# A change to a kernel

A Trainium2 kernel in Tile. Each change is traced through the code before it is run; then its result is given, and at the end why.

## The inputs

From the reference program:

~~~python
D_MODEL = 1024
BATCH = 1
SEQ = 1024
DEPTH = 1
GRID_W = 64
CTX_LEN = 256
CONV_DIM = 512
CONV_WIDTH = 31
MLSTM_HEADS = 4
MLSTM_HEAD_DIM = 128
MLSTM_DIM = MLSTM_HEADS * MLSTM_HEAD_DIM
MIX_DIM = CONV_DIM + MLSTM_DIM
N_GATES = 2 * 2 * MLSTM_HEADS
Q_OFF = 2 * CONV_DIM
K_OFF = Q_OFF + MLSTM_DIM
V_OFF = K_OFF + MLSTM_DIM
O_OFF = V_OFF + MLSTM_DIM
G_OFF = O_OFF + MLSTM_DIM
IN_DIM = G_OFF + N_GATES
K_SCALE = MLSTM_HEAD_DIM ** -0.5
CHUNK = 64
D_FF = 2816
FFN_CONV_WIDTH = 3
N_MOD = 6
EPS = 1e-6
kernel_name = 'hybrid_conformer_mlstm_prefix_block'
_drawn_inputs = setup_inputs
def setup_inputs(seed: int = 0) -> dict:
    key = jax.random.key(seed)
    ks = jax.random.split(key, 20)
    def nrm(k, shape, std):
        return std * jax.random.normal(k, shape, jnp.float32)
    x = nrm(ks[0], (BATCH, SEQ, D_MODEL), 1.0)
    c = nrm(ks[1], (BATCH, D_MODEL), 1.0)
    ctx = nrm(ks[2], (BATCH, CTX_LEN, D_MODEL), 1.0)
    c_ctx = nrm(ks[3], (D_MODEL,), 1.0)
    w_ada = nrm(ks[4], (DEPTH, D_MODEL, N_MOD * D_MODEL), 0.5 * D_MODEL ** -0.5)
    b_ada = nrm(ks[5], (DEPTH, N_MOD * D_MODEL), 0.02)
    norm_g = 1.0 + nrm(ks[6], (DEPTH, 4, D_MODEL), 0.02)
    w_in = nrm(ks[7], (DEPTH, D_MODEL, IN_DIM), D_MODEL ** -0.5)
    f_bias = jnp.linspace(3.0, 6.0, MLSTM_HEADS, dtype=jnp.float32) + nrm(ks[8], (DEPTH, 2, 1, MLSTM_HEADS), 0.1)
    i_bias = nrm(ks[9], (DEPTH, 2, 1, MLSTM_HEADS), 0.1)
    b_gates = jnp.concatenate([i_bias, f_bias], axis=2).reshape(DEPTH, N_GATES)
    conv_w = nrm(ks[10], (DEPTH, CONV_WIDTH, CONV_DIM), CONV_WIDTH ** -0.5)
    conv_b = nrm(ks[11], (DEPTH, CONV_DIM), 0.02)
    conv_ln_g = 1.0 + nrm(ks[12], (DEPTH, CONV_DIM), 0.02)
    conv_ln_b = nrm(ks[13], (DEPTH, CONV_DIM), 0.02)
    mlstm_norm_g = 1.0 + nrm(ks[14], (DEPTH, MLSTM_DIM), 0.02)
    w_out = nrm(ks[15], (DEPTH, MIX_DIM, D_MODEL), MIX_DIM ** -0.5)
    w_up = nrm(ks[16], (DEPTH, D_MODEL, 2 * D_FF), D_MODEL ** -0.5)
    ffn_conv_w = nrm(ks[17], (DEPTH, FFN_CONV_WIDTH, D_FF), FFN_CONV_WIDTH ** -0.5)
    ffn_conv_b = nrm(ks[18], (DEPTH, D_FF), 0.02)
    w_down = nrm(ks[19], (DEPTH, D_FF, D_MODEL), D_FF ** -0.5)
    return {'x': x, 'c': c, 'ctx': ctx, 'c_ctx': c_ctx, 'w_ada': w_ada, 'b_ada': b_ada,
            'norm_g': norm_g, 'w_in': w_in, 'b_gates': b_gates, 'conv_w': conv_w,
            'conv_b': conv_b, 'conv_ln_g': conv_ln_g, 'conv_ln_b': conv_ln_b,
            'mlstm_norm_g': mlstm_norm_g, 'w_out': w_out, 'w_up': w_up,
            'ffn_conv_w': ffn_conv_w, 'ffn_conv_b': ffn_conv_b, 'w_down': w_down}
def setup_inputs(seed=0):
    import zlib
    import numpy as np
    out = dict(_drawn_inputs(seed))
    spreads = {}
    factors = {'norm_g': 3.256,
     'conv_b': 6.336,
     'conv_ln_g': 8.0,
     'conv_ln_b': 8.0,
     'mlstm_norm_g': 8.0,
     'ffn_conv_b': 8.0}
    for name, (base, spread) in spreads.items():
        noise = np.random.default_rng([zlib.crc32(name.encode()), seed]).standard_normal(out[name].shape)
        drawn = base * np.exp(spread * noise) if base else spread * noise
        out[name] = jnp.asarray(drawn.astype(out[name].dtype))
    for name, factor in factors.items():
        out[name] = (out[name] * factor).astype(out[name].dtype)
    return out
~~~

## The kernel

This version passes the check below.

~~~python
from contextlib import ExitStack, contextmanager
import concourse.bass as bass
import concourse.tile as tile
from concourse import mybir
from concourse.masks import make_identity
from concourse._compat import with_exitstack
F32 = mybir.dt.float32
F32R = mybir.dt.float32r
AF = mybir.ActivationFunctionType
ALU = mybir.AluOpType
P = 128
D = 1024
KT = D // P
NX = 1024
NC = 256
DFF = 2816
NFF = DFF // P
HD = 128
NH = 4
EPS = 1e-6
K_SCALE = HD ** -0.5
CW = 31
W = 64
NS = 308
@with_exitstack
def hybrid_block(ctx: ExitStack, tc: tile.TileContext, x, cx, cc, small, gb, w_ada,
                 wblk, wva, wvb, w_out, w_up, w_down, out):
    nc = tc.nc
    act, dve, pool, pe, sp = nc.scalar, nc.vector, nc.gpsimd, nc.tensor, nc.sync
    ctx.enter_context(tc.manual_schedule(engines={mybir.EngineType.SP}))
    const = ctx.enter_context(tc.tile_pool(name="const", bufs=1))
    s16 = ctx.enter_context(tc.tile_pool(name="s16", bufs=6))
    wp = ctx.enter_context(tc.tile_pool(name="wp", bufs=11))
    rawp = ctx.enter_context(tc.tile_pool(name="rawp", bufs=3))
    t4 = ctx.enter_context(tc.tile_pool(name="t4", bufs=10))
    sm = ctx.enter_context(tc.tile_pool(name="sm", bufs=2))
    mm = ctx.enter_context(tc.tile_pool(name="mm", bufs=4, space=bass.MemoryType.PSUM))
    tp = ctx.enter_context(tc.tile_pool(name="tp", bufs=4, space=bass.MemoryType.PSUM))
    dr = ctx.enter_context(tc.tile_pool(name="dr", bufs=1, space=bass.MemoryType.DRAM))
    def S16(dt=F32):
        return s16.tile([P, 4096], dt, tag="s16", name="s16")
    def WT(n=1024, dt=F32R):
        return wp.tile([P, n], dt, tag="w", name="w")
    def RAW(n=1024):
        return rawp.tile([P, n], F32, tag="raw", name="raw")
    def T4(dt=F32, n=1024):
        return t4.tile([P, n], dt, tag="t4", name="t4")
    def MM():
        return mm.tile([P, 512], F32, tag="mm", name="mm")
    def TP():
        return tp.tile([P, 512], F32, tag="tp", name="tp")
    def H2(n=512):
        return sm.tile([P, 512], F32, tag="h2", name="h2", bufs=8)[:, 0:n]
    def SM(n, tag, p=P, dt=F32, bufs=None):
        return sm.tile([p, n], dt, tag=tag, name=tag, bufs=bufs)
    @contextmanager
    def prio(off):
        save = tc.cur_priority
        tc.cur_priority = save + off
        yield
        tc.cur_priority = save
    ident = const.tile([P, P], F32, name="ident")
    make_identity(nc, ident)
    ones = const.tile([P, P], F32, name="ones")
    pool.memset(ones, 1.0)
    eps = const.tile([P, 1], F32, name="eps")
    pool.memset(eps, EPS)
    zero = const.tile([P, 1], F32, name="zero")
    pool.memset(zero, 0.0)
    mhalf = const.tile([P, 4], F32, name="mhalf")
    pool.memset(mhalf, -0.5)
    tri = []
    for d in range(2):
        m = const.tile([P, P], F32, name=f"tri{d}")
        pool.memset(m, 1.0)
        sgn = 1 if d == 0 else -1
        pool.affine_select(out=m, in_=m, pattern=[[sgn, P]], compare_op=ALU.is_ge, fill=0.0,
                           base=0, channel_multiplier=-sgn)
        tri.append(m)
    sml = const.tile([P, NS], F32, name="sml")
    sp.dma_start(sml, small)
    b_ada = sml[:, 0:48].rearrange("p (c k) -> p c k", k=KT)
    norm_g = sml[:, 48:80].rearrange("p (c k) -> p c k", k=KT)
    conv_b, ln_g, ln_b, hn_g = sml[:, 80:84], sml[:, 84:88], sml[:, 88:92], sml[:, 92:96]
    conv_w = sml[:, 96:220].rearrange("p (j t) -> p j t", t=CW)
    fw = sml[:, 220:286].rearrange("p (f t) -> p f t", t=3)
    fb = sml[:, 286:308]
    def split(raw, n=1024, eng=None):
        hi, lo = WT(n), WT(n)
        act.activation(out=hi, in_=raw, func=AF.Copy)
        (eng or pool).tensor_tensor(out=lo, in0=raw, in1=hi.bitcast(F32), op=ALU.subtract)
        return hi, lo
    def rsqrt_pow(out, v, n, tag, scale=1.0):
        w = SM(n, tag + "w")
        dve.tensor_scalar(out=w, in0=v, scalar1=scale, scalar2=EPS, op0=ALU.mult, op1=ALU.add)
        pool.tensor_tensor(out=out, in0=w, in1=mhalf[:, 0:n], op=ALU.pow)
    def run(g):
        for _ in g:
            pass
    def mm_block(o, w, hi, lo, ks=range(KT)):
        for k in ks:
            pe.matmul(o, w[0][:, k], hi[:, k], start=(k == 0), stop=False)
            pe.matmul(o, w[0][:, k], lo[:, k], start=False, stop=False)
            yield
        for k in ks:
            pe.matmul(o, w[1][:, k], hi[:, k], start=False, stop=(k == KT - 1))
            if k % 2:
                yield
    def load_raw(i):
        r = RAW()
        sp.dma_start(r, wblk[i])
        return r
    def split_blk(r, eng=None):
        hi, lo = split(r, eng=eng)
        return hi.rearrange("p (k n) -> p k n", k=8), lo.rearrange("p (k n) -> p k n", k=8)
    def load_blk(i):
        return split_blk(load_raw(i))
    xT = [S16().rearrange("p (k n) -> p k n", n=NX) for _ in range(2)]
    hT = []
    for hf in range(2):
        hi, lo = S16(F32R), S16(F32R)
        hT.append((hi.rearrange("p (k n) -> p k n", k=8), lo.rearrange("p (k n) -> p k n", k=8)))
    ss = SM(8, "ssx")
    rst = SM(8, "rstx")
    xt = {}
    AB = const.tile([P, 4, 8], F32, name="AB")
    mod = const.tile([P, 2, 6, 8], F32, name="mod")
    b1 = const.tile([P, 8], F32, name="b1")
    b4 = const.tile([P, 8], F32, name="b4")
    dve.tensor_scalar(out=b1, in0=b_ada[:, 1], scalar1=1.0, scalar2=None, op0=ALU.add)
    dve.tensor_scalar(out=b4, in0=b_ada[:, 4], scalar1=1.0, scalar2=None, op0=ALU.add)
    def x_load(hf):
        for t in range(4 * hf, 4 * hf + 4):
            xt[t] = T4()
            sp.dma_start(xt[t], x[t * P:(t + 1) * P, :])
    def x_norm(t):
        junk = hT[1][1][:, 2 * (t % 4):2 * (t % 4) + 2, :]
        act.activation(out=junk, in_=xt[t].rearrange("p (k n) -> p k n", k=2), func=AF.Square, accum_out=ss[:, t:t + 1])
        rsqrt_pow(rst[:, t:t + 1], ss[:, t:t + 1], 1, f"x{t % 2}", 1.0 / D)
        dve.tensor_scalar(out=xt[t], in0=xt[t], scalar1=rst[:, t:t + 1], scalar2=None, op0=ALU.mult)
    def x_pair(pr, PS):
        for q in range(4):
            ps = PS()
            for kk in range(2):
                for t in range(2):
                    pe.transpose(ps[:, kk * 256 + t * P:kk * 256 + (t + 1) * P],
                                 xt[2 * pr + t][:, (2 * q + kk) * P:(2 * q + kk + 1) * P], ident)
            dst = xT[q // 2][:, 2 * q % 4:2 * q % 4 + 2, pr * 256:(pr + 1) * 256]
            src = ps.rearrange("p (k n) -> p k n", k=2)
            if q % 2:
                dve.tensor_copy(out=dst, in_=src)
            else:
                act.copy(out=dst, in_=src)
    def silu_rows(dst, w, eng=None):
        sp.dma_start(dst[0:1, :], cc[w:w + 1, :])
        for hf in range(2):
            ps = TP()
            pe.matmul(ps, ones[0:1, :], dst[0:1, hf * 512:(hf + 1) * 512], start=True, stop=True)
            act.activation(out=dst[:, hf * 512:(hf + 1) * 512], in_=ps, func=AF.Silu)
    def mod_sum(r, s, w, ch, k):
        dve.scalar_tensor_tensor(out=r, in0=r, scalar=1.0, in1=s, op0=ALU.mult, op1=ALU.mult,
                                 accum_out=mod[:, w, ch, k:k + 1])
    def scale_shift(w, ch, A, B, g, ks=slice(0, KT)):
        one = b1 if ch == 0 else b4
        dve.tensor_tensor(out=A[:, ks], in0=mod[:, w, ch + 1, ks], in1=one[:, ks], op=ALU.add)
        dve.tensor_tensor(out=A[:, ks], in0=A[:, ks], in1=g[:, ks], op=ALU.mult)
        dve.tensor_tensor(out=B[:, ks], in0=mod[:, w, ch, ks], in1=b_ada[:, ch, ks], op=ALU.add)
    ada_raw = {}
    def mod_load(k):
        for ch in (1, 0):
            a = WT(1024, F32) if k < 2 else T4()
            sp.dma_start(a, w_ada[ch * KT + k])
            ada_raw[k, ch] = a
    def mod_k(k):
        for ch in (1, 0):
            mod_sum(ada_raw[k, ch], sx, 0, ch, k)
        scale_shift(0, 0, AB[:, 0], AB[:, 2], norm_g[:, 0], slice(k, k + 1))
    def mod_apply(k, hf):
        hi, lo = hT[hf]
        tmp = H2()
        src = xT[k // 4][:, k % 4, hf * 512:(hf + 1) * 512]
        if k >= 6 and hf:
            dve.tensor_scalar(out=tmp, in0=src, scalar1=AB[:, 0, k:k + 1], scalar2=AB[:, 2, k:k + 1], op0=ALU.mult,
                              op1=ALU.add)
            dve.tensor_copy(out=hi[:, k, :], in_=tmp)
        else:
            act.activation(out=tmp, in_=src, func=AF.Identity, scale=AB[:, 0, k:k + 1], bias=AB[:, 2, k:k + 1])
            act.activation(out=hi[:, k, :], in_=tmp, func=AF.Copy)
        (dve if k >= 6 and hf else pool).tensor_tensor(out=lo[:, k, :], in0=tmp, in1=hi[:, k, :].bitcast(F32),
                                                       op=ALU.subtract)
    u = {}
    def glu_evac(j, hf, pg, pa):
        sig = H2()
        act.activation(out=sig, in_=pg, func=AF.Sigmoid)
        dve.tensor_tensor(out=u[j][:, hf * 512:(hf + 1) * 512], in0=pa, in1=sig, op=ALU.mult)
    def conv(j):
        uv = u[j].rearrange("p (r c) -> p r c", c=W)
        act.activation(out=accf[:, j], in_=u[j], func=AF.Identity, scale=conv_w[:, j, 15:16],
                       bias=conv_b[:, j:j + 1])
        for t in range(CW):
            o = t - 15
            if o == 0:
                continue
            lo, hi = max(0, -o), min(W, W - o)
            dst = acc[:, j, :, lo:hi]
            dve.scalar_tensor_tensor(out=dst, in0=uv[:, :, lo + o:hi + o], scalar=conv_w[:, j, t:t + 1],
                                     in1=dst, op0=ALU.mult, op1=ALU.add)
    AB2 = const.tile([P, 2, 8], F32, name="AB2")
    Gt = {}
    def ada_stream(jobs):
        for w, ch, done in jobs:
            s = ada_rows(w)
            for k in range(KT):
                r = RAW()
                sp.dma_start(r, w_ada[ch * KT + k])
                mod_sum(r, s, w, ch, k)
                yield
            if done:
                done()
    rows = {}
    def ada_rows(w):
        if w not in rows:
            rows[w] = T4()
            silu_rows(rows[w], w)
        return rows[w]
    def gate_row(ch, g):
        gc = SM(8, "gcl", bufs=1)
        dve.tensor_tensor(out=gc, in0=mod[:, 0, ch], in1=b_ada[:, ch], op=ALU.add)
        dve.tensor_tensor(out=gc, in0=gc, in1=norm_g[:, g], op=ALU.mult)
        dg = RAW()
        for k in range(KT):
            act.mul(out=dg[:, k * P:(k + 1) * P], in_=ident, mul=gc[:, k:k + 1])
        G = SM(1024, "G", bufs=1)
        for hf in range(2):
            cs = slice(hf * 512, (hf + 1) * 512)
            ps = TP()
            pe.matmul(ps, ones, dg[:, cs], start=True, stop=True)
            act.copy(out=G[:, cs], in_=ps)
        Gt[ch] = G
    ada_g = ada_stream(((1, 1, None), (1, 0, lambda: scale_shift(1, 0, AB[:, 1], AB[:, 3], norm_g[:, 0])),
                        (0, 4, None), (0, 3, lambda: scale_shift(0, 3, AB2[:, 0], AB2[:, 1], norm_g[:, 2])),
                        (0, 2, None)))
    def ada_step(n):
        for _ in range(n):
            next(ada_g, None)
    def ctx_prepare():
        nonlocal hcT
        ct = [T4() for _ in range(2)]
        for t in range(2):
            sp.dma_start(ct[t], cx[t * P:(t + 1) * P, :])
        ssc = SM(2, "ssc")
        rsc = SM(2, "rsc")
        for t in range(2):
            junk = RAW()
            act.activation(out=junk, in_=ct[t], func=AF.Square, accum_out=ssc[:, t:t + 1])
        rsqrt_pow(rsc, ssc, 2, "c", 1.0 / D)
        for t in range(2):
            dve.tensor_scalar(out=ct[t], in0=ct[t], scalar1=rsc[:, t:t + 1], scalar2=None, op0=ALU.mult)
        hcT = S16(F32R).rearrange("p (w k n) -> p w k n", w=2, k=8)
        for k2 in range(4):
            ps = TP()
            for kk in range(2):
                for t in range(2):
                    pe.transpose(ps[:, kk * 256 + t * P:kk * 256 + (t + 1) * P],
                                 ct[t][:, (2 * k2 + kk) * P:(2 * k2 + kk + 1) * P], ident)
            tmp = H2()
            for kk in range(2):
                k = 2 * k2 + kk
                dve.tensor_scalar(out=tmp[:, kk * 256:(kk + 1) * 256], in0=ps[:, kk * 256:(kk + 1) * 256],
                                  scalar1=AB[:, 1, k:k + 1], scalar2=AB[:, 3, k:k + 1], op0=ALU.mult, op1=ALU.add)
            hi, lo = hcT[:, 0, 2 * k2:2 * k2 + 2, :], hcT[:, 1, 2 * k2:2 * k2 + 2, :]
            tv = tmp.rearrange("p (k n) -> p k n", k=2)
            act.activation(out=hi, in_=tv, func=AF.Copy)
            dve.tensor_tensor(out=lo, in0=tv, in1=hi.bitcast(F32), op=ALU.subtract)
    hcT = None
    acc = accf = None
    def load_pair(j):
        raws = load_raw(2 * j), load_raw(2 * j + 1)
        return split_blk(raws[0]), split_blk(raws[1])
    def v_split(pas):
        n = 256 + 16 * pas
        wv = wvb if pas else wva
        pieces = []
        for (k0, k1) in ((0, 3), (3, 6), (6, 8)) if pas else ((0, 4), (4, 8)):
            r = RAW()
            c = (k1 - k0) * n
            sp.dma_start(r[:, 0:c], wv[:, k0 * n:k1 * n])
            hi, lo = WT(), WT()
            act.activation(out=hi[:, 0:c], in_=r[:, 0:c], func=AF.Copy)
            pool.tensor_tensor(out=lo[:, 0:c], in0=r[:, 0:c], in1=hi[:, 0:c].bitcast(F32), op=ALU.subtract)
            for k in range(k0, k1):
                s = slice((k - k0) * n, (k - k0 + 1) * n)
                pieces.append((hi[:, s], lo[:, s]))
        return pieces
    def glu0(j, k, hfs=(0, 1)):
        for hf in hfs:
            hi, lo = hT[hf]
            for q in range(2):
                run(mm_block(ps0[j, hf][q], wg[j][q], hi, lo, (k,)))
    ET = mybir.EngineType
    wg = {}
    ps0 = {}
    with tc.manual_schedule(engines={ET.SP}):
        sx = SM(1024, "G", bufs=1)
        rows[0] = sx
        silu_rows(sx, 0)
        x_load(0)
        mod_load(0)
        raws = load_raw(0), load_raw(1)
        x_load(1)
        x_norm(0)
        x_norm(1)
        x_pair(0, TP)
        x_norm(2)
        x_norm(3)
        x_pair(1, MM)
        mod_k(0)
        wg[0] = split_blk(raws[0], dve), split_blk(raws[1], dve)
        mod_apply(0, 0)
        raws = load_raw(2), load_raw(3)
        x_norm(4)
        x_norm(5)
        x_pair(2, TP)
        for hf in range(2):
            ps0[0, hf] = MM(), MM()
        glu0(0, 0, (0,))
        x_norm(6)
        x_norm(7)
        x_pair(3, TP)
        for k in range(1, KT):
            mod_load(k)
        mod_apply(0, 1)
        glu0(0, 0, (1,))
        wg[1] = split_blk(raws[0], dve), split_blk(raws[1], dve)
        for hf in range(2):
            ps0[1, hf] = TP(), TP()
        for k in range(1, KT):
            mod_k(k)
            mod_apply(k, 0)
            mod_apply(k, 1)
            glu0(0, k)
            if k == 1:
                glu0(1, 0)
            glu0(1, k)
        nxt_w = load_pair(2)
    for j in range(2):
        u[j] = T4()
        for hf in range(2):
            glu_evac(j, hf, *ps0[j, hf])
    acc = S16().rearrange("p (j r c) -> p j r c", j=4, c=W)
    accf = acc.rearrange("p j r c -> p j (r c)")
    vw = None
    with prio(100000):
        conv(0)
        conv(1)
    for j in range(2, 4):
        (wgl, wa), nxt_w = nxt_w, None
        if j < 3:
            nxt_w = load_pair(j + 1)
        else:
            vw = v_split(1)
        ada_step(8)
        u[j] = T4()
        for hf in range(2):
            hi, lo = hT[hf]
            pg, pa = MM(), MM()
            for q, w in ((pg, wgl), (pa, wa)):
                run(mm_block(q, w, hi, lo))
            glu_evac(j, hf, pg, pa)
        with prio(100000):
            conv(j)
    vx = {}
    vc = T4(F32, 8 * 129).rearrange("p (c h n) -> p c h n", c=2, h=NH)
    pool.memset(vc[:, :, :, 128:129], 1.0)
    gIF = H2(320).rearrange("p (y n) -> p y n", y=2)
    pool.memset(gIF, 0.0)
    gt = H2()
    gx = gt[:, 0:256].rearrange("p (y n) -> p y n", y=2)
    sp.dma_start(gx, gb.partition_broadcast(P))
    def gcols(t):
        st = 72 if t < 2 else 62
        return gIF[:, :, t:t + 2 * st].rearrange("p y (d e) -> p y d e", d=2)[:, :, :, 0:31:10]
    def gcol(d, h, c):
        return h * 10 + 2 + c if d == 0 else 64 + h * 10 + (c if c >= 0 else 10 + c)
    def hslice(t):
        if t < 2:
            return hcT[:, 0, :, t * P:(t + 1) * P], hcT[:, 1, :, t * P:(t + 1) * P]
        t -= 2
        hi, lo = hT[t // 4]
        s = slice((t % 4) * P, (t % 4 + 1) * P)
        return hi[:, :, s], lo[:, :, s]
    def vpass(pas, pieces):
        n = 256 + 16 * pas
        for h in (2 * pas, 2 * pas + 1):
            if h in vx:
                continue
            vx[h] = WT(8 * 129, F32).rearrange("p (c n) -> p c n", n=129)
            pool.memset(vx[h][:, :, 128:129], 1.0)
        for i, t in enumerate((2, 3, 4, 5, 6, 7, 8, 9, 0, 1)):
            if pas and i == 5:
                ctx_prepare()
            hi, lo = hslice(t)
            ps = MM()
            for k in range(KT):
                yield
                w = pieces[k]
                o = ps[:, 0:n]
                pe.matmul(o, hi[:, k], w[0], start=(k == 0), stop=False)
                pe.matmul(o, hi[:, k], w[1], start=False, stop=False)
                pe.matmul(o, lo[:, k], w[0], start=False, stop=(k == KT - 1))
            for h2 in range(2):
                h = 2 * pas + h2
                dst = vc[:, t, h, 0:128] if t < 2 else vx[h][:, t - 2, 0:128]
                act.copy(out=dst, in_=ps[:, h2 * 128:(h2 + 1) * 128])
            if pas:
                gv = ps[:, 256:272].rearrange("p (d y h) -> p d y h", d=2, y=2)
                dve.tensor_copy(out=gcols(t), in_=gv.rearrange("p d y h -> p y d h"))
    Rd = dr.tile([2, 40, P], F32, name="Rd")
    G128 = lambda n: const.tile([P, P], F32, name=n)
    ccol, ecol, wcol, thr, dec = (G128(n) for n in ("ccol", "ecol", "wcol", "thr", "dec"))
    def gates():
        gt2 = H2()
        dve.tensor_tensor(out=gx, in0=gIF[:, :, 0:P], in1=gx, op=ALU.add)
        gi, xf = gx[:, 0], gx[:, 1]
        ax = gt[:, 256:384]
        act.activation(out=ax, in_=xf, func=AF.Abs)
        act.activation(out=ax, in_=ax, func=AF.Exp, scale=-1.0)
        u1 = gt[:, 384:512]
        dve.tensor_scalar(out=u1, in0=ax, scalar1=1.0, scalar2=None, op0=ALU.add)
        dve.scalar_tensor_tensor(out=ax, in0=u1, scalar=-1.0, in1=ax, op0=ALU.add, op1=ALU.subtract)
        act.activation(out=u1, in_=u1, func=AF.Ln)
        dve.scalar_tensor_tensor(out=xf, in0=xf, scalar=0.0, in1=ax, op0=ALU.min, op1=ALU.add)
        dve.tensor_tensor(out=xf, in0=xf, in1=u1, op=ALU.subtract)
        yield
        yield
        ps = TP()
        for d in range(2):
            pe.matmul(ps[:, d * 64:(d + 1) * 64], tri[d], xf[:, d * 64:(d + 1) * 64], start=True, stop=True)
        pe.matmul(ps[0:1, 128:256], ones[:, 0:1], xf, start=True, stop=True)
        for d in range(2):
            dve.tensor_scalar(out=tri[d], in0=tri[d], scalar1=2e30, scalar2=-1e30, op0=ALU.mult, op1=ALU.add)
        bS = ax
        dve.tensor_copy(out=bS, in_=ps[:, 0:P])
        row = H2()[0:1, :]
        bl, ml, mo, mi = (row[:, n * P:(n + 1) * P] for n in range(4))
        dve.tensor_copy(out=bl, in_=ps[0:1, P:2 * P])
        dve.tensor_tensor(out=ccol, in0=gi, in1=bS, op=ALU.subtract)
        yield
        ps = TP()
        pe.transpose(ps[:, 0:P], ccol, ident)
        cT = u1
        dve.tensor_copy(out=cT, in_=ps[:, 0:P])
        M = gt2[:, 0:P]
        pool.memset(M, 0.0)
        dve.tensor_tensor_scan(out=M[0:40], data0=cT[0:40], data1=cT[0:40], initial=-3e38, op0=ALU.max, op1=ALU.max)
        dve.tensor_tensor_scan(out=M[64:104][:, ::-1], data0=cT[64:104][:, ::-1], data1=cT[64:104][:, ::-1],
                               initial=-3e38, op0=ALU.max, op1=ALU.max)
        sc = SM(4, "gsc", bufs=1)
        def last(dst, src):
            dve.tensor_copy(out=dst[0:64], in_=src[0:64, 127:128])
            dve.tensor_copy(out=dst[64:128], in_=src[64:128, 0:1])
        last(sc[:, 0:1], M)
        yield
        pe.transpose(ps[0:1, P:2 * P], sc[:, 0:1], ident)
        dve.tensor_copy(out=ml, in_=ps[0:1, P:2 * P])
        dve.memset(row[:, 2 * P:4 * P], 0.0)
        for h in range(NH):
            a = slice(h * 10, h * 10 + 10)
            dve.tensor_tensor_scan(out=mo[:, a], data0=ml[:, a], data1=bl[:, a], initial=0.0, op0=ALU.max, op1=ALU.add)
            a = slice(64 + h * 10, 64 + h * 10 + 10)
            dve.tensor_tensor_scan(out=mo[:, a][:, ::-1], data0=ml[:, a][:, ::-1], data1=bl[:, a][:, ::-1],
                                   initial=0.0, op0=ALU.max, op1=ALU.add)
        hc = lambda r, o: r[:, o:o + 40].rearrange("p (h c) -> p h c", h=NH)
        dve.tensor_copy(out=hc(mi, 0)[:, :, 1:10], in_=hc(mo, 0)[:, :, 0:9])
        dve.tensor_copy(out=hc(mi, 64)[:, :, 0:9], in_=hc(mo, 64)[:, :, 1:10])
        yield
        ps = TP()
        pe.matmul(ps[:, 0:1], mi, ones[0:1, 0:1], start=True, stop=True)
        mic = sc[:, 1:2]
        dve.tensor_copy(out=mic, in_=ps[:, 0:1])
        R, Wr = M, gt2[:, P:2 * P]
        dve.tensor_scalar(out=R, in0=M, scalar1=mic, scalar2=-1.0, op0=ALU.max, op1=ALU.mult)
        last(sc[:, 2:3], R)
        act.activation(out=Wr, in_=R, func=AF.Exp, bias=mic)
        eT = cT
        act.activation(out=eT, in_=cT, func=AF.Exp, bias=sc[:, 2:3])
        for d in range(2):
            sp.dma_start(Rd[d], R[64 * d:64 * d + 40])
        last(sc[:, 3:4], Wr)
        db = gi
        dve.tensor_copy(out=db, in_=sc[:, 3:4].to_broadcast((P, P)))
        pe.transpose(ps[:, 0:P], Wr, ident)
        pe.transpose(ps[:, P:2 * P], eT, ident)
        pe.transpose(ps[:, 2 * P:3 * P], R, ident)
        pe.matmul(ps[:, 3 * P:4 * P], db, ident, start=True, stop=True)
        dve.tensor_copy(out=wcol, in_=ps[:, 0:P])
        dve.tensor_copy(out=ecol, in_=ps[:, P:2 * P])
        dve.tensor_tensor(out=thr, in0=ps[:, 2 * P:3 * P], in1=bS, op=ALU.subtract)
        act.activation(out=thr, in_=thr, func=AF.Exp)
        dve.tensor_copy(out=dec, in_=ps[:, 3 * P:4 * P])
    def weave(a, b, ra, rb):
        live = [True, True]
        while live[0] or live[1]:
            for i, (g, r) in enumerate(((a, ra), (b, rb))):
                for _ in range(r):
                    if live[i] and next(g, StopIteration) is StopIteration:
                        live[i] = False
    ada_step(3)
    for _ in vpass(1, vw):
        pass
    vw = v_split(0)
    ada_step(3)
    for h in range(2):
        vx[h] = WT(8 * 129, F32).rearrange("p (c n) -> p c n", n=129)
        pool.memset(vx[h][:, :, 128:129], 1.0)
    order = [8, 12, 9, 10, 11, 13, 14, 15, 16, 17, 18, 19]
    ahead = {8: load_blk(8)}
    weave(vpass(0, vw), gates(), 12, 1)
    def proj(i, evac):
        w = ahead.pop(i)
        n = order.index(i) + 1
        if n < len(order):
            ahead[order[n]] = load_blk(order[n])
        ada_step(3)
        for hf in range(2):
            hi, lo = hT[hf]
            ps = MM()
            yield from mm_block(ps, w, hi, lo)
            evac(hf, ps)
        return w
    kT = [T4() for _ in range(NH)]
    C0 = WT(8 * 129, F32).rearrange("p (h d n) -> p h d n", h=NH, d=2)
    kTc = {}
    def project_k(h):
        def ek(hf, ps):
            act.activation(out=kT[h][:, hf * 512:(hf + 1) * 512], in_=ps, func=AF.Copy, scale=K_SCALE)
        w = yield from proj(8 + h, ek)
        ps = MM()
        yield from mm_block(ps[:, 0:256], w, hcT[:, 0], hcT[:, 1])
        kTc[h] = H2(256)
        act.activation(out=kTc[h], in_=ps[:, 0:256], func=AF.Copy, scale=K_SCALE)
    def upd(kw, v, cprev, decay, dst):
        ps = TP()
        pe.matmul(ps[:, 0:129], kw, v, start=True, stop=True)
        if cprev is None:
            dve.tensor_copy(out=dst, in_=ps[:, 0:129])
        else:
            dve.scalar_tensor_tensor(out=dst, in0=cprev, scalar=decay, in1=ps[:, 0:129], op0=ALU.mult, op1=ALU.add)
    def kscaled(src, n, t0, d, h):
        kw = H2(n * P)
        dve.tensor_tensor(out=kw.rearrange("p (t e) -> p t e", t=n), in0=src.rearrange("p (t e) -> p t e", t=n),
                          in1=ecol[:, gcol(d, h, t0):gcol(d, h, t0) + n].unsqueeze(2).to_broadcast((P, n, P)),
                          op=ALU.mult)
        return kw
    def ctx_state(h):
        ps = TP()
        for t in range(2):
            pe.transpose(ps[:, t * P:(t + 1) * P], kTc[h][:, t * P:(t + 1) * P], ident)
            yield
        for d, (a, b) in ((0, (0, 1)), (1, (1, 0))):
            kw = kscaled(ps[:, 0:256], 2, -2, d, h)
            yield
            upd(kw[:, a * P:(a + 1) * P], vc[:, a, h, :], None, None, C0[:, h, d])
            yield
            upd(kw[:, b * P:(b + 1) * P], vc[:, b, h, :], C0[:, h, d], dec[:, gcol(d, h, b - 2):gcol(d, h, b - 2) + 1], C0[:, h, d])
    def project_q(h):
        qT = T4()
        def eq(hf, ps):
            act.copy(out=qT[:, hf * 512:(hf + 1) * 512], in_=ps)
        yield from proj(12 + h, eq)
        qs[h] = qT
    def mlstm_head(h):
        qT = qs[h]
        Dt = []
        for d in range(2):
            r = T4()
            r0 = h * 10 + 2 * (1 - d)
            sp.dma_start(r.rearrange("p (c n) -> p c n", n=P), Rd[d, r0:r0 + 8, :].partition_broadcast(P))
            for c in range(8):
                s = slice(c * P, (c + 1) * P)
                dve.scalar_tensor_tensor(out=r[:, s], in0=r[:, s], scalar=ccol[:, gcol(d, h, c):gcol(d, h, c) + 1],
                                         in1=tri[d], op0=ALU.add, op1=ALU.min)
            act.activation(out=r, in_=r, func=AF.Exp)
            Dt.append(r)
        kw = {}
        for g in range(2):
            ps = TP()
            for t in range(4):
                pe.transpose(ps[:, t * P:(t + 1) * P], kT[h][:, (4 * g + t) * P:(4 * g + t + 1) * P], ident)
                yield
            for d in range(2):
                kw[d, g] = kscaled(ps, 4, 4 * g, d, h)
        Cs = [WT(8 * 129, F32).rearrange("p (c d n) -> p c d n", c=4, d=2) for _ in range(2)]
        def centry(d, c):
            return Cs[c // 4][:, c % 4, d]
        act.copy(out=centry(0, 0), in_=C0[:, h, 0])
        act.copy(out=centry(1, 7), in_=C0[:, h, 1])
        for i in range(7):
            for d in range(2):
                c = i if d == 0 else 7 - i
                nx = c + 1 if d == 0 else c - 1
                upd(kw[d, c // 4][:, (c % 4) * P:(c % 4 + 1) * P], vx[h][:, c, :], centry(d, c),
                    dec[:, gcol(d, h, c):gcol(d, h, c) + 1], centry(d, nx))
                yield
        st = SM(48, "st").rearrange("p (c s) -> p c s", s=6)
        mv = SM(16, "mv").rearrange("p (c s) -> p c s", s=2)
        for g in range(2):
            hh = H2().rearrange("p (c n) -> p c n", n=P)
            s_ps = TP()
            for t in range(4):
                s = slice((4 * g + t) * P, (4 * g + t + 1) * P)
                pe.matmul(s_ps[:, t * P:(t + 1) * P], kT[h][:, s], qT[:, s], start=True, stop=True)
                yield
            for d in range(2):
                p = Dt[d][:, g * 512:(g + 1) * 512]
                dve.tensor_tensor(out=p, in0=s_ps, in1=p, op=ALU.mult)
            for t in range(4):
                if t == 2 and pend and hn is not None:
                    yield from tails()
                c = 4 * g + t
                cs = slice(c * P, (c + 1) * P)
                pv, pc = TP(), TP()
                nv = pv[:, 0:258].rearrange("p (d n) -> p d n", d=2)
                nc_ = pc[:, 0:258].rearrange("p (d n) -> p d n", d=2)
                pe.matmul(pc[:, 0:258], qT[:, cs], Cs[c // 4][:, c % 4].rearrange("p d n -> p (d n)"),
                          start=True, stop=True)
                yield
                for d in range(2):
                    pe.matmul(nv[:, d], Dt[d][:, cs], vx[h][:, c, :], start=True, stop=True)
                    yield
                gc = gcol(0, h, c)
                gs = slice(gc, gc + 63, 62)
                dn = SM(4, "dn")
                rr, rw = dn[:, 0:2], dn[:, 2:4]
                one = lambda v: v[:, :, 128:129].rearrange("p d o -> p (d o)")
                dve.tensor_tensor(out=rr, in0=one(nc_), in1=wcol[:, gs], op=ALU.mult)
                dve.tensor_tensor(out=rr, in0=one(nv), in1=rr, op=ALU.add)
                dve.scalar_tensor_tensor(out=rw, in0=rr, scalar=-1.0, in1=rr, op0=ALU.mult, op1=ALU.max)
                dve.tensor_tensor(out=rr, in0=rw, in1=thr[:, gs], op=ALU.max)
                dve.reciprocal(out=rr, in_=rr)
                dve.tensor_tensor(out=rw, in0=rr, in1=wcol[:, gs], op=ALU.mult)
                act.mul(out=hh[:, t], in_=nv[:, 0, 0:128], mul=rr[:, 0:1])
                for src, w in ((nv[:, 1], rr[:, 1:2]), (nc_[:, 0], rw[:, 0:1]), (nc_[:, 1], rw[:, 1:2])):
                    dve.scalar_tensor_tensor(out=hh[:, t], in0=src[:, 0:128], scalar=w, in1=hh[:, t],
                                             op0=ALU.mult, op1=ALU.add)
                dve.bn_stats(out=st[:, c], in_=hh[:, t])
                dve.bn_aggr(out=mv[:, c], in_=st[:, c])
            pend.append((h, g, hh, mv))
    def head_tail(h, g, hh, mv):
        rs = SM(4, "hrs")
        rsqrt_pow(rs, mv[:, 4 * g:4 * g + 4, 1], 4, "h")
        ps = TP()
        for t in range(4):
            dve.tensor_scalar(out=hh[:, t], in0=hh[:, t], scalar1=mv[:, 4 * g + t, 0:1], scalar2=rs[:, t:t + 1],
                              op0=ALU.subtract, op1=ALU.mult)
        for t in range(4):
            yield
            pe.transpose(ps[:, t * P:(t + 1) * P], hh[:, t], ident)
        dst = hn[:, h, g * 512:(g + 1) * 512]
        if (h, g) in sigs:
            dve.scalar_tensor_tensor(out=dst, in0=ps, scalar=hn_g[:, h:h + 1], in1=sigs[h, g], op0=ALU.mult,
                                     op1=ALU.mult)
        else:
            act.mul(out=dst, in_=ps, mul=hn_g[:, h:h + 1])
            hn_done.add((h, g))
    def tails():
        while pend:
            yield from head_tail(*pend.pop(0))
    hn = None
    pend, sigs, hn_done = [], {}, set()
    def project_o(j):
        def eo(hf, ps):
            sg = H2()
            act.activation(out=sg, in_=ps, func=AF.Sigmoid)
            if (j, hf) in hn_done:
                d = hn[:, j, hf * 512:(hf + 1) * 512]
                dve.tensor_tensor(out=d, in0=d, in1=sg, op=ALU.mult)
            else:
                sigs[j, hf] = sg
        yield from proj(16 + j, eo)
    uf = accf
    def conv_norm():
        for hf in range(2):
            xh = [T4().rearrange("p (t n) -> p t n", n=512) for _ in range(2)]
            mv = SM(8, "cmv").rearrange("p (t s) -> p t s", s=2)
            st = SM(24, "cst").rearrange("p (t s) -> p t s", s=6)
            for t in range(4):
                ps = TP()
                tok = slice((4 * hf + t) * P, (4 * hf + t + 1) * P)
                for j in range(4):
                    pe.transpose(ps[:, j * P:(j + 1) * P], uf[:, j, tok], ident)
                    yield
                dve.bn_stats(out=st[:, t], in_=ps)
                dve.bn_aggr(out=mv[:, t], in_=st[:, t])
                dve.tensor_scalar(out=xh[t // 2][:, t % 2], in0=ps, scalar1=mv[:, t, 0:1], scalar2=None,
                                  op0=ALU.subtract)
            rs = SM(4, "crs")
            rsqrt_pow(rs, mv[:, :, 1], 4, "h")
            for t in range(4):
                dve.tensor_scalar(out=xh[t // 2][:, t % 2], in0=xh[t // 2][:, t % 2], scalar1=rs[:, t:t + 1],
                                  scalar2=None, op0=ALU.mult)
            for j in range(4):
                ps = TP()
                for t in range(4):
                    pe.transpose(ps[:, t * P:(t + 1) * P], xh[t // 2][:, t % 2, j * P:(j + 1) * P], ident)
                    yield
                act.activation(out=uf[:, j, hf * 512:(hf + 1) * 512], in_=ps, func=AF.Silu,
                               scale=ln_g[:, j:j + 1], bias=ln_b[:, j:j + 1])
        conv_done.append(True)
    qs = {}
    conv_done = []
    def seq(*gens):
        for g in gens:
            yield from g
    def ctx_states(*hs):
        for h in hs:
            while h not in kTc:
                yield
            for _ in range(8):
                yield
            yield from ctx_state(h)
    def heads(*hs):
        for h in hs:
            while h not in qs:
                yield
            yield from mlstm_head(h)
            if h == 2:
                yield from conv_norm()
    mix = []
    wo = {0: [], 1: []}
    wo_ps = {}
    x1d = dr.tile([NX, D], F32, name="x1d")
    ssy = const.tile([P, 8, 2], F32, name="ssy")
    def mix_split(ks):
        for hf in range(2):
            if len(mix) < 2:
                mix.append(tuple(S16(F32R).rearrange("p (k n) -> p k n", k=8) for _ in range(2)))
            hi, lo = mix[hf]
            s = slice(hf * 512, (hf + 1) * 512)
            for k in ks:
                src = uf[:, k, s] if k < 4 else hn[:, k - 4, s]
                act.activation(out=hi[:, k], in_=src, func=AF.Copy)
                dve.tensor_tensor(out=lo[:, k], in0=src, in1=hi[:, k].bitcast(F32), op=ALU.subtract)
    def wo_load(c, kk):
        r = RAW()
        sp.dma_start(r.rearrange("p (k n) -> p k n", k=2),
                     w_out[2 * kk * P:(2 * kk + 2) * P, c * 512:(c + 1) * 512].rearrange("(k p) n -> p k n", p=P))
        hi, lo = split(r, eng=dve)
        for k in range(2):
            wo[c].append((hi[:, k * 512:(k + 1) * 512], lo[:, k * 512:(k + 1) * 512]))
    def wo_mm(ps, t, c, k):
        hi, lo = mix[t // 4]
        s = slice((t % 4) * P, (t % 4 + 1) * P)
        w = wo[c][k]
        pe.matmul(ps, hi[:, k, s], w[0], start=(k == 0), stop=False)
        pe.matmul(ps, hi[:, k, s], w[1], start=False, stop=False)
        pe.matmul(ps, lo[:, k, s], w[0], start=False, stop=(k == KT - 1))
    def wo_conv():
        while not conv_done:
            yield
        wo_load(0, 0)
        mix_split(range(4))
        wo_load(0, 1)
        for t in range(4):
            wo_ps[t] = MM()
        for k in range(4):
            for t in range(4):
                wo_mm(wo_ps[t], t, 0, k)
                yield
    run(project_k(0))
    weave(project_q(0), ctx_states(0), 3, 2)
    weave(seq(project_k(1), project_k(2), project_k(3)), seq(heads(0), ctx_states(1, 2, 3)), 3, 2)
    hn = S16().rearrange("p (h n) -> p h n", h=NH)
    weave(seq(*(project_q(h) for h in range(1, NH)), *(project_o(j) for j in range(NH)), wo_conv()),
          seq(heads(1, 2, 3), tails()), 3, 5)
    ada_step(100)
    gate_row(2, 1)
    for kk in (2, 3):
        wo_load(0, kk)
    mix_split(range(4, 8))
    y0 = [T4().rearrange("p (t n) -> p t n", n=512) for _ in range(4)]
    for t in range(8):
        if t < 4:
            ps = wo_ps[t]
        else:
            ps = MM()
        for k in range(4 if t < 4 else 0, KT):
            wo_mm(ps, t, 0, k)
        dve.tensor_tensor(out=y0[t // 2][:, t % 2], in0=ps, in1=Gt[2][:, 0:512], op=ALU.mult)
        junk = H2()
        act.activation(out=junk, in_=ps, func=AF.Square, accum_out=ssy[:, t, 0:1])
    for kk in range(4):
        wo_load(1, kk)
    h2T = {}
    xh = {}
    def out_tile(t):
        xr = T4()
        sp.dma_start(xr, x[t * P:(t + 1) * P, :])
        ps = MM()
        for k in range(KT):
            wo_mm(ps, t, 1, k)
            yield
        yg = H2()
        act.activation(out=yg, in_=ps, func=AF.Square, accum_out=ssy[:, t, 1:2])
        s1 = SM(1, "s1")
        dve.tensor_tensor(out=s1, in0=ssy[:, t, 0:1], in1=ssy[:, t, 1:2], op=ALU.add)
        r1 = SM(1, "r1")
        rsqrt_pow(r1, s1, 1, "y", 1.0 / D)
        dve.tensor_tensor(out=yg, in0=ps, in1=Gt[2][:, 512:1024], op=ALU.mult)
        x1 = T4()
        dve.scalar_tensor_tensor(out=x1[:, 0:512], in0=y0[t // 2][:, t % 2], scalar=r1, in1=xr[:, 0:512],
                                 op0=ALU.mult, op1=ALU.add)
        dve.scalar_tensor_tensor(out=x1[:, 512:1024], in0=yg, scalar=r1, in1=xr[:, 512:1024],
                                 op0=ALU.mult, op1=ALU.add)
        sp.dma_start(x1d[t * P:(t + 1) * P, :], x1)
        s2 = SM(1, "s2")
        act.activation(out=xr, in_=x1, func=AF.Square, accum_out=s2)
        r2 = SM(1, "r2")
        rsqrt_pow(r2, s2, 1, "z", 1.0 / D)
        dve.tensor_scalar(out=xr, in0=x1, scalar1=r2, scalar2=None, op0=ALU.mult)
        xh[t] = xr
    def h2_half(hf):
        hi = S16(F32R).rearrange("p (k n) -> p k n", k=8)
        lo = S16(F32R).rearrange("p (k n) -> p k n", k=8)
        h2T[hf] = (hi, lo)
        for k in range(KT):
            ps = TP()
            for t in range(4):
                pe.transpose(ps[:, t * P:(t + 1) * P], xh[4 * hf + t][:, k * P:(k + 1) * P], ident)
            yield
            tmp = H2()
            act.activation(out=tmp, in_=ps, func=AF.Identity, scale=AB2[:, 0, k:k + 1], bias=AB2[:, 1, k:k + 1])
            dve.tensor_copy(out=hi[:, k], in_=tmp)
            dve.tensor_tensor(out=lo[:, k], in0=tmp, in1=hi[:, k].bitcast(F32), op=ALU.subtract)
    cuts = [0, 2, 4, 7, 10, 13, 16, 19, 22]
    groups = [list(range(a, b)) for a, b in zip(cuts, cuts[1:])]
    zt = {}
    wt = {}
    def up_raw(f):
        raws = [RAW() for _ in range(2)]
        for q in range(2):
            sp.dma_start(raws[q], w_up[2 * f + q])
        return raws
    def up_load(f, raws=None, engs=(None, None)):
        ws = []
        for q, r in enumerate(raws or up_raw(f)):
            hi, lo = split(r, eng=engs[q])
            ws.append((hi.rearrange("p (k n) -> p k n", k=8), lo.rearrange("p (k n) -> p k n", k=8)))
        wt[f] = ws
    def up_half(f, hf):
        if f not in zt:
            zt[f] = (T4(F32R), T4(F32R))
        hi, lo = h2T[hf]
        pg, pv = MM(), MM()
        for q, ps in ((0, pg), (1, pv)):
            w = wt[f][q]
            yield from mm_block(ps, w, hi, lo)
        g = H2()
        act.activation(out=g, in_=pg, func=AF.Identity, scale=fw[:, f, 1:2], bias=fb[:, f:f + 1])
        g3, p3 = g.rearrange("p (r c) -> p r c", c=W), pg.rearrange("p (r c) -> p r c", c=W)
        dve.scalar_tensor_tensor(out=g3[:, :, 1:W], in0=p3[:, :, 0:W - 1], scalar=fw[:, f, 0:1],
                                 in1=g3[:, :, 1:W], op0=ALU.mult, op1=ALU.add)
        dve.scalar_tensor_tensor(out=g3[:, :, 0:W - 1], in0=p3[:, :, 1:W], scalar=fw[:, f, 2:3],
                                 in1=g3[:, :, 0:W - 1], op0=ALU.mult, op1=ALU.add)
        act.activation(out=g, in_=g, func=AF.Silu)
        dve.tensor_tensor(out=g, in0=pv, in1=g, op=ALU.mult)
        s = slice(hf * 512, (hf + 1) * 512)
        zh, zl = zt[f]
        act.activation(out=zh[:, s], in_=g, func=AF.Copy)
        dve.tensor_tensor(out=zl[:, s], in0=g, in1=zh[:, s].bitcast(F32), op=ALU.subtract)
    def load_down(grp, c):
        wd = []
        for i in range(0, len(grp), 2):
            nn = min(2, len(grp) - i)
            r = RAW()
            f0 = grp[i]
            sp.dma_start(r[:, 0:nn * 512].rearrange("p (k n) -> p k n", k=nn),
                         w_down[f0 * P:(f0 + nn) * P, c * 512:(c + 1) * 512].rearrange("(k p) n -> p k n", p=P))
            hi, lo = WT(), WT()
            act.activation(out=hi[:, 0:nn * 512], in_=r[:, 0:nn * 512], func=AF.Copy)
            pool.tensor_tensor(out=lo[:, 0:nn * 512], in0=r[:, 0:nn * 512], in1=hi[:, 0:nn * 512].bitcast(F32),
                               op=ALU.subtract)
            for k in range(nn):
                wd.append((hi[:, k * 512:(k + 1) * 512], lo[:, k * 512:(k + 1) * 512]))
        return wd
    def down_mm(grp, wd, t):
        ps = TP()
        s = slice(t * P, (t + 1) * P)
        for i, f in enumerate(grp):
            zh, zl = zt[f]
            pe.matmul(ps, zh[:, s], wd[i][0], start=(i == 0), stop=False)
            pe.matmul(ps, zh[:, s], wd[i][1], start=False, stop=False)
            pe.matmul(ps, zl[:, s], wd[i][0], start=False, stop=(i == len(grp) - 1))
        return ps
    def down(gi):
        grp = groups[gi]
        if gi < len(groups) - 1:
            for c in range(2):
                wd = load_down(grp, c)
                for t in range(8):
                    ps = down_mm(grp, wd, t)
                    y = yacc[t // 4][:, t % 4, c * 512:(c + 1) * 512]
                    if gi == 0:
                        dve.tensor_copy(out=y, in_=ps)
                    else:
                        dve.tensor_tensor(out=y, in0=ps, in1=y, op=ALU.add)
            return
        wds = [load_down(grp, c) for c in range(2)]
        x1s = [S16().rearrange("p (t n) -> p t n", t=4) for _ in range(2)]
        for b in range(2):
            sp.dma_start(x1s[b], x1d[b * 512:(b + 1) * 512, :].rearrange("(t p) n -> p t n", p=P))
        for t in range(8):
            ya = yacc[t // 4][:, t % 4]
            s2 = SM(2, "s2f")
            for c in range(2):
                ps = down_mm(grp, wds[c], t)
                y = ya[:, c * 512:(c + 1) * 512]
                dve.tensor_tensor(out=y, in0=ps, in1=y, op=ALU.add)
                junk = H2()
                act.activation(out=junk, in_=y, func=AF.Square, accum_out=s2[:, c:c + 1])
                dve.tensor_tensor(out=y, in0=y, in1=Gt[5][:, c * 512:(c + 1) * 512], op=ALU.mult)
            s1 = SM(1, "s1")
            dve.tensor_tensor(out=s1, in0=s2[:, 0:1], in1=s2[:, 1:2], op=ALU.add)
            r = SM(1, "r1")
            rsqrt_pow(r, s1, 1, "y", 1.0 / D)
            for c in range(2):
                cs = slice(c * 512, (c + 1) * 512)
                dve.scalar_tensor_tensor(out=ya[:, cs], in0=ya[:, cs], scalar=r, in1=x1s[t // 4][:, t % 4, cs],
                                         op0=ALU.mult, op1=ALU.add)
                sp.dma_start(out[0, t * P:(t + 1) * P, cs], ya[:, cs])
    for t in range(6):
        if t == 2:
            raws = up_raw(0)
        run(out_tile(t))
    up_load(0, raws, (None, dve))
    weave(seq(out_tile(6), out_tile(7)), h2_half(0), 2, 1)
    up_load(1)
    run(up_half(0, 0))
    weave(up_half(1, 0), h2_half(1), 3, 1)
    yacc = [S16().rearrange("p (t n) -> p t n", t=4) for _ in range(2)]
    run(up_half(0, 1))
    run(up_half(1, 1))
    nxt = 2
    del rows[0]
    ada_g = ada_stream(((0, 5, lambda: gate_row(5, 3)),))
    for gi, grp in enumerate(groups):
        upto = min(grp[-1] + 2, NFF)
        while nxt < upto:
            up_load(nxt)
            ada_step(3)
            for hf in range(2):
                run(up_half(nxt, hf))
            nxt += 1
        down(gi)
_OUTS = [((1, 1024, 1024), 'float32')]
def layout(inputs):
    import numpy as np
    g = {k: np.asarray(v) for k, v in inputs.items()}
    c8 = lambda v: np.asarray(v).reshape(-1, P).T
    blk = lambda w: np.ascontiguousarray(w.reshape(KT, P, -1).transpose(1, 0, 2)).reshape(P, -1)
    x = g['x'].reshape(NX, D)
    cx = g['ctx'].reshape(NC, D)
    w_in = g['w_in'][0]
    sm = np.zeros((P, NS), x.dtype)
    sm[:, 0:48] = c8(g['b_ada'][0])
    sm[:, 48:80] = c8(g['norm_g'][0])
    sm[:, 80:84] = c8(g['conv_b'][0])
    sm[:, 84:88] = c8(g['conv_ln_g'][0])
    sm[:, 88:92] = c8(g['conv_ln_b'][0])
    sm[:, 92:96] = c8(g['mlstm_norm_g'][0])
    sm[:, 96:220] = g['conv_w'][0].reshape(CW, 4, P).transpose(2, 1, 0).reshape(P, -1)
    sm[:, 220:286] = g['ffn_conv_w'][0].reshape(3, NFF, P).transpose(2, 1, 0).reshape(P, -1)
    sm[:, 286:308] = c8(g['ffn_conv_b'][0])
    cc = np.stack([g['c'][0], g['c_ctx']])
    bg = g['b_gates'][0].reshape(2, 2, NH)
    w_ada = np.ascontiguousarray(g['w_ada'][0].T).reshape(48, P, D)
    gb = np.zeros((2, P), x.dtype)
    gb[1] = 30.0
    for d in range(2):
        for y in range(2):
            gb[y, 64 * d:64 * d + 40] = np.repeat(bg[d, y], 10)
    offs = []
    for j in range(4):
        offs += [512 + j * P, j * P]
    for h in range(4):
        offs += [1536 + h * P]
    for h in range(4):
        offs += [1024 + h * P]
    for j in range(4):
        offs += [2560 + j * P]
    wblk = np.stack([blk(w_in[:, o:o + P]) for o in offs])
    wva = blk(w_in[:, 2048:2304])
    wvb = blk(np.concatenate([w_in[:, 2304:2560], w_in[:, 3072:3088]], axis=1))
    wu = g['w_up'][0]
    w_up = np.stack([blk(wu[:, q * DFF + f * P:q * DFF + (f + 1) * P]) for f in range(NFF) for q in (1, 0)])
    return {'x': x, 'cx': cx, 'cc': cc, 'small': sm, 'gb': gb, 'w_ada': w_ada,
            'wblk': wblk, 'wva': wva, 'wvb': wvb, 'w_out': g['w_out'][0], 'w_up': w_up, 'w_down': g['w_down'][0]}
def kernel(**inputs):
    import numpy as _np
    import concourse.bacc as _bacc
    import concourse.tile as _tile
    from concourse import mybir as _mybir
    from concourse.bass_utils import run_bass_kernel_spmd as _run
    nc = _bacc.Bacc("TRN2", target_bir_lowering=False, num_devices=1, dynamic_dma_scratch_size=2048)
    arrays, args = {}, []
    for name, a in layout(inputs).items():
        a = _np.ascontiguousarray(a)
        arrays[f"in_{name}_dram"] = a
        args.append(nc.dram_tensor(f"in_{name}_dram", a.shape, _mybir.dt.from_np(a.dtype), kind="ExternalInput").ap())
    for i, (shape, dtype) in enumerate(_OUTS):
        dt = _mybir.dt.from_np(_np.dtype(dtype))
        args.append(nc.dram_tensor(f"out_{i}_dram", shape, dt, kind="ExternalOutput").ap())
    with _tile.TileContext(nc) as tc:
        hybrid_block(tc, *args)
    r = _run(nc, [arrays], core_ids=[0])
    got = tuple(r.results[0][f"out_{i}_dram"] for i in range(len(_OUTS)))
    return got[0]
~~~

## The check

Each version is built for the chip and then run in the instruction-level simulator with its race detector on. The run must end, and the outputs must be finite and agree with the reference within bounds. A version can fail by a data race, a semaphore race, a deadlock, NaN or inf, wrong values, a read of memory that it has not written, or a refusal by the build. The simulator fills memory that was never written with NaN and refuses most reads of bytes that still belong to an earlier tile. Tile gives a tile its slot at its first write; tiles of one tag take their slots in the order in which the code first writes them, while other ready work may be reordered; a deadlock over slots is found when the kernel is built. The race detector takes semaphore waits and drains, with what follows from them, as order. Queue order serves between TensorE's matmuls and transposes, except in the row-tile case below; on another engine it does not order a compute instruction's write after an earlier compute instruction's read, whatever the distance. It also counts as data races, when nothing orders them, two engines on one PSUM bank and 32-partition quadrant, reads included; two matmuls from different row tiles of one tiling mode into one bank and quadrant; and two Pool instructions in which different Q7 cores both read or both write the same 16 partitions, the cores being counted from each operand's start partition. A wait on an engine's compute instruction covers its earlier compute instructions. Most reads of SBUF or PSUM bytes last written under another tensor's name are refused, padding included.

## Change 1, to the kernel above

~~~diff
--- before.py
+++ after.py
@@ -214,9 +214,9 @@
                 r = RAW()
                 sp.dma_start(r, w_ada[ch * KT + k])
                 mod_sum(r, s, w, ch, k)
+                if done and k == KT - 1:
+                    done()
                 yield
-            if done:
-                done()
     rows = {}
     def ada_rows(w):
         if w not in rows:
@@ -343,6 +343,7 @@
                 glu0(1, 0)
             glu0(1, k)
         nxt_w = load_pair(2)
+    ada_step(16)
     for j in range(2):
         u[j] = T4()
         for hf in range(2):
@@ -359,7 +360,6 @@
             nxt_w = load_pair(j + 1)
         else:
             vw = v_split(1)
-        ada_step(8)
         u[j] = T4()
         for hf in range(2):
             hi, lo = hT[hf]
@@ -505,11 +505,9 @@
                 for _ in range(r):
                     if live[i] and next(g, StopIteration) is StopIteration:
                         live[i] = False
-    ada_step(3)
     for _ in vpass(1, vw):
         pass
     vw = v_split(0)
-    ada_step(3)
     for h in range(2):
         vx[h] = WT(8 * 129, F32).rearrange("p (c n) -> p c n", n=129)
         pool.memset(vx[h][:, :, 128:129], 1.0)
@@ -521,7 +519,7 @@
         n = order.index(i) + 1
         if n < len(order):
             ahead[order[n]] = load_blk(order[n])
-        ada_step(3)
+        ada_step(2)
         for hf in range(2):
             hi, lo = hT[hf]
             ps = MM()
~~~

### Trace

1. The hunks, in order.
- `ada_stream`: `done()` moves from after the eighth resume to before the eighth `yield` of a job. It touches `AB`, `AB2` and, for the later stream, `gate_row(5, 3)`.
- `ada_step(16)` goes before `glu_evac` of j = 0, 1. It touches tags `t4` (`rows[1]`), `tp` (two tiles), `raw` (16 tiles), `mod[:, 1]` and the SP queue.
- `ada_step(8)` leaves the j = 2, 3 loop.
- Both `ada_step(3)` calls around `vpass(1, vw)` go.
- `proj` takes 2 steps, not 3.

2. Count the steps. Five jobs of 8 make 40. The early call takes 16, which is jobs (1,1) and (1,0). `order` has 12 entries, so `proj` runs 12 times and takes 24. The sum is 40. `ada_step(100)` then only ends the generator, so `gate_row(2, 1)` has all of `mod[:, 0, 2]` before it.

3. Who writes `AB[:, 1]` and `AB[:, 3]` before `ctx_prepare` reads them? In the old code the seventeenth resume, in the removed `ada_step(3)`, ran `scale_shift(1, 0, ...)`. Now `if done and k == KT - 1: done()` runs inside the sixteenth step, after the `mod_sum` of k = 7. The eight columns of `mod[:, 1, 0]` and `mod[:, 1, 1]` are written by then. The removed call is therefore not needed for this read.

4. `AB2` is written by the done of (0,3), at step 32, in the eighth `proj`. Its reader `h2_half` comes after all `proj` calls. For the second stream, step 8 falls in the third `ada_step(3)`, where the old ninth resume also ran. `del rows[0]` still precedes it, and the `G` slot of `Gt[2]` has its last reader in `out_tile(7)`, earlier.

5. The new place of `ada_step(16)`. The first step calls `ada_rows(1)`, whose `silu_rows` writes `ps = TP()` twice. Tag `tp` has 4 slots, and `ps0[1, hf] = TP(), TP()` holds all four. Their last readers are in `glu_evac(1, ...)`, which now stands later in the code. Can the silu matmul and `glu_evac` wait on each other?

6. Follow what `glu_evac(1, hf, ...)` needs.
- Its PSUM operands come from `glu0(1, k)`, whose blocks and `mod_load` transfers are earlier on SP.
- `sig = H2()` comes from 8 slots; the earlier `tmp` tiles have all their readers earlier.
- `u[1]` is a `t4` tile, first written after `rows[1]` and `u[0]`. The first write of `rows[1]` is `sp.dma_start(dst[0:1, :], cc[w:w + 1, :])`, which needs no PSUM. The 8 `xt` and 12 `ada_raw` tiles before it are freed by `x_pair` and `mod_sum`, all earlier. So `rows[1]`, `u[0]` and `u[1]` get slots from 10.

7. Does SP order close a cycle? SP is scheduled by hand: load 4, load 5, the `cc` row, then 16 `raw` loads on 3 slots. Loads 4 and 5 are freed by their splits; the twelfth `w` tile against 11 slots waits for `wg[0]`, last read by earlier matmuls. A later ada load waits for a `mod_sum`, which waits for Silu, which waits for a `tp` slot, which waits for `glu_evac(1)`. That last needs no SP transfer after the `cc` row. Loads 6 and 7 queue behind and are not needed by it. The chain has an end.

8. Queue order on the other engines. Only SP is under `manual_schedule`. A silu matmul without a slot is not ready, so the evacuation on ACT and DVE, which is ready, can be placed first; the `mod_sum` instructions follow. `tp` first-write order is kept, since no other `tp` tile is needed for `glu_evac`. The slots are taken from a pool on release: `kT` and `vc` outlive more than ten later `t4` tiles.

9. Late ada loads in `proj`. Each adds two `raw` tiles, read at once by `mod_sum`; `load_blk` splits at once. The `w` tiles are four `vx`, `C0`, two `Cs` and two pairs of weights: 11, as before. Every `raw` wait rests on earlier code, so Dt loads queued on SP cannot close a loop with it. `sx` in `rows[0]` is last read at step 40, before `G` is taken by `gate_row(2, 1)`.

10. Operands are unchanged in kind, and no manual semaphore is touched. PSUM evacuation before reuse is a tile release, so a bank conflict on the `tp` slots is closed by that wait. The Trainium skill's PSUM page on accumulation: each silu matmul has `start=True`, which clears the bits of its own bank, held by no open group once the slot is free.

11. Weighing. Values are the same sums in the same form. The riskiest new access is the `TP()` write in `silu_rows` ahead of `glu_evac(1, ...)`; it is closed by `glu_evac(j, hf, *ps0[j, hf])` depending on nothing behind it. The remaining risk is a slot deadlock if the scheduler would not go past the blocked matmul. The forecast is a pass.

Verdict before the run: it passes the check (chance of passing: 73 in 100).

### Result

The version passed the check.

## Why change 1 passed

A near version read memory that it had not written, or went out of bounds:

~~~text
RuntimeError: Attempt to read data for sbuf tensor AB_112 (id: 22) accessed memory that's uninitialized
~~~

From that version to this one:

~~~diff
--- before.py
+++ after.py
@@ -215,7 +215,7 @@
                 sp.dma_start(r, w_ada[ch * KT + k])
                 mod_sum(r, s, w, ch, k)
+                if done and k == KT - 1:
+                    done()
                 yield
-            if done:
-                done()
     rows = {}
     def ada_rows(w):
~~~

The place most easily broken is `ctx_prepare`, called inside `vpass(1, vw)`, which reads `AB[:, 1, k:k + 1]` and `AB[:, 3, k:k + 1]`. Only `scale_shift(1, 0, AB[:, 1], AB[:, 3], norm_g[:, 0])`, the `done` of job (1,0), writes those slices.

With the old placement a job's `done()` runs after its eighth `yield`, so only on the next resume. `ada_step(16)` would stop at that `yield`. The seventeenth resume would first come in `ada_step(2)` of the first `proj`, after both `vpass` calls. The near version is exactly this, and its message names `AB_112` as uninitialized; that the bytes are columns 1 and 3 is likely, since the message gives no index.

Here `if done and k == KT - 1:` with `done()` stands before the `yield`, so the sixteenth step writes the slices, after all eight `mod_sum` calls of each of the two jobs. In the kernel before the change, the seventeenth resume came in the `ada_step(3)` before `vpass(1, vw)`, which this change removes. The deciding rule comes from the code and the message: a generator stops at its `yield`, and code after it waits for the next resume.

The moved silu rows did not deadlock: `glu_evac(1, ...)`, which frees the `tp` slots, needs nothing behind them.

On a chip. No chip run of this version is shown, and a pass in the simulator leaves that open.

The trace in hindsight. The forecast was right. Step 3 decided it: the done of job (1,0) runs in the sixteenth step, before `ctx_prepare`. Step 11 ranked the `tp` slots as riskier; the build completing settles that doubt, which step 8 closed partly by a guess at the scheduler.

Step 7, "the twelfth `w` tile against 11 slots waits for `wg[0]`": in write order the twelfth is the last of `wg[1]` and waits for a `mod_load(0)` tile; the sixteenth, twelfth still live, waits for `wg[0]`.

Step 8, "`kT` and `vc` outlive more than ten later `t4` tiles": `vc` sees at most nine before its last read (two `ct`, four `kT`, one `qT`, two `Dt`), and `kT[0]` at most six (three `kT`, one `qT`, two `Dt`).

To carry over. When calls that advance a generator are moved or resized, count resumes up to each reader of what the generator's completion callback writes, and check whether the callback runs before the last `yield` or only on the resume after it.
